# A change to a kernel

A Trainium2 kernel in raw Bass. Each change is traced through the code before it is run; then its result is given, and at the end why.

## The inputs

From the reference program:

~~~python
D_MODEL = 1024
BATCH = 1
SEQ = 256
DEPTH = 1
DEC_BATCH = 8
DEC_SEQ = 4
PAST_LEN = 256
PAGE_SIZE = 128
HEAD_DIM = 64
N_MIXERS = 4
MIX_W = D_MODEL
GROUP_W = MIX_W // N_MIXERS
H_A = GROUP_W // HEAD_DIM
H_B = GROUP_W // HEAD_DIM
H_C = GROUP_W // HEAD_DIM
H_D = GROUP_W // HEAD_DIM
LORA_W = 64
LORA_A = 64
LORA_G = 128
A_PROJ = 3 * GROUP_W + LORA_W + LORA_A + LORA_G
B_PROJ = 3 * GROUP_W + H_B
C_PROJ = 2 * GROUP_W
D_PROJ = 3 * GROUP_W
IN_W = A_PROJ + B_PROJ + C_PROJ + D_PROJ
IN_SPLITS = (A_PROJ, A_PROJ + B_PROJ, A_PROJ + B_PROJ + C_PROJ)
CHUNK = 128
Q_BLOCK = 128
DIL_PATTERNS = ((128, 1), (512, 4), (2048, 16))
DIL_MAX_WINDOW = 2048
N_MEM = 256
CA_HEADS = 4
CA_HEAD_DIM = D_MODEL // CA_HEADS
CA_W = CA_HEADS * CA_HEAD_DIM
PEER_HEADS = 8
PEER_DK = 256
N_KEYS = 128
N_EXPERTS = N_KEYS * N_KEYS
PEER_TOPK = 16
PEER_BLOCK = 128
FORGET_BIAS = 3.0
NORM_EPS = 1e-6
GN_EPS = 64e-5
NEG_INF = -1e30
kernel_name = "hybrid_rwkv7_fox_sgu_dilated_peer_step"
~~~

The reference program's inputs, by name, type and shape:

~~~text
x_prompt: float32 [1, 256, 1024]
x_sample: float32 [8, 4, 1024]
mem_prompt: float32 [1, 256, 1024]
state_a_wkv: float32 [1, 8, 4, 64, 64]
state_a_shift: float32 [1, 8, 1024]
cache_b_k: float32 [1, 20, 128, 4, 64]
cache_b_v: float32 [1, 20, 128, 4, 64]
cache_b_logf: float32 [1, 20, 128, 4]
cache_d_k: float32 [1, 8, 256, 4, 64]
cache_d_v: float32 [1, 8, 256, 4, 64]
cache_mem_k: float32 [1, 8, 256, 4, 256]
cache_mem_v: float32 [1, 8, 256, 4, 256]
page_table: int32 [8, 2]
norm_g: float32 [1, 3, 1024]
w_in: float32 [1, 1024, 3076]
b_f: float32 [1, 4]
a_mu: float32 [1, 1024]
a_w0: float32 [1, 256]
a_w2: float32 [1, 64, 256]
a_a0: float32 [1, 256]
a_a2: float32 [1, 64, 256]
a_g2: float32 [1, 128, 256]
a_kk: float32 [1, 256]
a_ka: float32 [1, 256]
a_rk: float32 [1, 4, 64]
a_lnw: float32 [1, 256]
a_lnb: float32 [1, 256]
c_lng: float32 [1, 256]
c_lnb: float32 [1, 256]
c_ws: float32 [1, 4, 128, 128]
c_bs: float32 [1, 4, 128]
out_g: float32 [1, 1024]
w_out: float32 [1, 1024, 1024]
ca_mem_g: float32 [1, 1024]
ca_wq: float32 [1, 1024, 1024]
ca_wk: float32 [1, 1024, 1024]
ca_wv: float32 [1, 1024, 1024]
ca_wo: float32 [1, 1024, 1024]
peer_wq: float32 [1, 1024, 2048]
peer_keys: float32 [1, 8, 2, 128, 128]
peer_u: float32 [1, 16384, 1024]
peer_v: float32 [1, 16384, 1024]
final_g: float32 [1024]
~~~

## The kernel

This version passes the check below. Parts that the changes do not touch are left out, as marked.

~~~python
from contextlib import ExitStack
import concourse.bass as bass
import numpy as np
from concourse import mybir
ALU = mybir.AluOpType
ACT = mybir.ActivationFunctionType
F32 = mybir.dt.float32
I32 = mybir.dt.int32
U32 = mybir.dt.uint32
X = mybir.AxisListType.X
P = 128
D = 1024
KC = D // P
T = 256
B, Q = 8, 4
TS = B * Q
N = T + TS
TILES = [(0, P), (P, P), (T, TS)]
# ... lines 19 to 23 left out
CH = 32
HEADS, TOPK, NK = 8, 16, 128
# ... lines 26 to 28 left out
BLOCKS = (
    [("w_in", 256 * i, 256, "F") for i in range(6)]
    + [("w_in", 1536, 260, "T"), ("w_in", 1796, 256, "F"), ("w_in", 2052, 256, "T"),
       ("w_in", 2308, 256, "F"), ("w_in", 2564, 256, "F"), ("w_in", 2820, 256, "T")]
    + [("ca_wk", 256 * i, 256, "F") for i in range(4)]
    + [("ca_wv", 256 * i, 256, "T") for i in range(4)]
    + [("w_out", 256 * i, 256, "T") for i in range(4)]
    + [("ca_wq", 256 * i, 256, "F") for i in range(4)]
    + [("ca_wo", 256 * i, 256, "T") for i in range(4)]
    + [("peer_wq", 256 * i, 256, "F") for i in range(8)]
# ... lines 39 to 44 stand in the diff
BQ, BK, CU, DQ, DK = 8, 10, 12, 14, 16
TBV, TLF, TCV, TDV, TW = 0, 256, 260, 516, 772
def linear_units():
    units, last = [], []
    for b, (name, c0, n, form) in enumerate(BLOCKS):
# ... lines 50 to 55 left out
UNITS, LAST = linear_units()
# ... lines 57 to 61 left out
def constants():
# ... lines 63 to 98 left out
        mult = sum(((off >= 0) & (off <= w) & (off % d == 0)) * 1.0 for w, d in DIL)
# ... lines 100 to 107 left out
    cols["iota16"] = np.tile(np.arange(16.0), (P, 1))
# ... lines 109 to 111 left out
    where, at = {}, 0
# ... lines 113 to 116 left out
CONST, CONST_AT = constants()
# ... lines 118 to 124 left out
class Steps:
# ... lines 126 to 128 left out
    def sem(self, name):
        if name not in self.sems:
            self.sems[name] = self.new(name)
            self.order.setdefault(name, [])
        return self.sems[name]
    def inc(self, name, step=None):
        s = self.sem(name)
        self.order[name].append(step)
        return s, 1
    def at(self, name, step):
        s = self.sem(name)
        order = self.known.get(name)
        return s, 1 if order is None else order.index(step) + 1
    def now(self, name):
        return self.sem(name), len(self.order[name])
# ... lines 144 to 151 stand in the diff
    put("const", CONST.shape[1])
    put("cols", NCOLS)
    put("xT", KC, N)
    put("W", RING, KC, WCOLS)
    put("YT", KC, N)
# ... lines 157 to 164 left out
    at[0] = base
    put("hT", 18, N)
    put("hTok", 3, TW)
    at[0] = max(at[0], norms_end)
# ... lines 169 to 200 left out
    end, at[0] = at[0], mix
# ... lines 202 to 218 left out
    mix2, at[0] = at[0], mix
    put("SQ", KC, N)
    put("RS", 4, N)
    at[0] = mix2
    assert at[0] <= nc.sbuf_usable_end, at[0]
    at[0] = max(at[0], end)
    at[0] = base
# ... lines 226 to 231 stand in the diff
    put("MK", KC, MEM)
    put("MV", 2, D)
    put("MR", 4, KC * MEM)
    put("SCx", 2, 256)
# ... lines 236 to 251 stand in the diff
    put("cur2", 2, NK)
    put("cand", TOPK, TOPK)
    put("cand2", TOPK, TOPK)
    put("eq", 2, TOPK, TOPK)
    put("ts", 2, TOPK)
    put("ti", 2, TOPK, dt=U32)
    put("tif", 2, TOPK)
    put("bj", 2, TOPK, dt=U32)
# ... lines 260 to 270 stand in the diff
    with ctx:
        S = Steps(lambda n: ctx.enter_context(nc.semaphore(n)), steps_known)
        M = sbuf_map(nc)
        PS = ctx.enter_context(nc.psum_tensor("ps", [P, 8, 512], F32))
        block = ctx.enter_context(nc.Block())
        program(nc, io, S, M, PS, block)
    return S.order
def program(nc, io, S, M, PS, block):
    inc, at, now = S.inc, S.at, S.now
    def cst(name, rows=P, cols=None):
        a, n = CONST_AT[name]
        return M["const"][0:rows, a:a + (cols or n)]
    def col(name, chunk, p0=0, p1=P):
# ... lines 284 to 288 left out
    xT, W, YT, stat, stage = M["xT"], M["W"], M["YT"], M["stat"], M["stage"]
# ... lines 290 to 296 left out
    rT, kT, vT = hT[:, 0:2, :], hT[:, 2:4, :], hT[:, 4:6, :]
    ORDER = (
        [("lin", b) for b in range(12)] + [("rw_pre", 0), ("lin", 12), ("rw_kk", 0), ("lin", 13), ("lin", 14),
         ("rw_vec", 0), ("rw_tile", 0), ("rw_tile", 1), ("rw_scan", 0), ("rw_tile", 2), ("rw_sample", 0), ("rw_out", 0)]
        + [("lf", 0), ("lin", 15), ("lin", 16), ("lin", 17), ("attn", 0), ("sgu", 0), ("lin", 18), ("lin", 19),
# ... lines 302 to 311 stand in the diff
    def peer_tiles():
        return ((0, 0, 8), (1, 8, 8), (2, 16, 2))
    AUNITS = [(BQ, BK, TBV, 2, h, qb) for h in range(4) for qb in range(2)] \
        + [(DQ, DK, TDV, 6, h, qb) for h in range(4) for qb in range(2)]
    NA = len(AUNITS)
    SC, PT, LFU, lf, soft = (M[k] for k in ("SC", "PT", "LFU", "lf", "soft"))
# ... lines 318 to 321 left out
        for par in range(2):
# ... lines 323 to 343 left out
    def _(sp):
        sp.dma_start(M["x"][:, 0, :], io["x_all"][0:P, :]).then_inc(S.sem("x0_in"), 16)
        sp.dma_start(M["cols"][:], io["cols"]).then_inc(S.sem("cols_in"), 16)
        sp.dma_start(M["const"][:], io["const"]).then_inc(S.sem("const_in"), 16)
        sp.dma_start(M["x"][:, 1, :], io["x_all"][P:T, :]).then_inc(S.sem("x1_in"), 16)
        sp.dma_start(M["x"][0:TS, 2, :], io["x_all"][T:N, :]).then_inc(S.sem("x2_in"), 16)
        for t in range(2):
            sp.dma_start(M["xm"][:, t, :], io["mem_prompt"][t * P:(t + 1) * P, :]).then_inc(S.sem(f"xm{t}_in"), 16)
        def load_block(b):
            name, c0, n, _ = BLOCKS[b]
            if b >= RING:
                sp.wait_ge(S.sem("pe_lin"), LAST[b - RING])
            sp.dma_start(W[:, b % RING, :, 0:n], io[name].rearrange("(k p) n -> p k n", p=P)[:, :, c0:c0 + n])\
                .then_inc(S.sem(f"w{b % RING}_in"), 16)
# ... lines 358 to 364 left out
        for a, n, name in ((0, GW, "c_lng"), (GW, GW, "c_lnb"), (2 * GW, 4, "b_f")):
            sp.dma_start(M["rows"][:, a:a + n], io[name].to_broadcast([P, n])).then_inc(S.sem("rows_in"), 16)
        for b in range(3, 20):
            load_block(b)
        sp.wait_ge(*at("act_lin", ("unit", LAST[11])))
        n_out = 0
        for name, src in (("o_bk", hT[:, BK:BK + 2, :]), ("o_dk", hT[:, DK:DK + 2, :]),
                          ("o_tok0", hTok[:, 0, :]), ("o_tok1", hTok[:, 1, :]), ("o_tok2", hTok[0:TS, 2, :])):
            sp.dma_start(io[name], src).then_inc(S.sem("out_sp"), 16)
# ... lines 374 to 380 left out
        sp.wait_ge(*at("dve_y", "a"))
# ... lines 382 to 389 left out
        sp.wait_ge(*at("dve_sg", ("v", 2)))
# ... lines 391 to 396 left out
        for t, (t0, m) in enumerate(TILES):
            sp.dma_start(X1[0:m, t, :], io["x_all"][t0:t0 + m, :]).then_inc(S.sem("X1_in"), 16)
        for r in range(3):
            sp.dma_start(gr[:, r, :], io["gains"][r:r + 1, :].to_broadcast([P, D])).then_inc(S.sem("gr_in"), 16)
        sp.dma_start(MK[:], io["o_memk"].rearrange("(c p) m -> p c m", p=P)).then_inc(S.sem("mk_in"), 16)
        sp.dma_start(MV[:], io["o_memv"].rearrange("(k p) n -> p k n", p=P)).then_inc(S.sem("mv_in"), 16)
        for b in range(23, 28):
            load_block(b)
        for i in range(2 * B):
            if i >= 4:
# ... lines 407 to 416 stand in the diff
        for t, (t0, m) in enumerate(TILES):
            sp.wait_ge(*at("dve_fin", ("y", t)))
            sp.dma_start(io["o_y"][t0:t0 + m, :], X1[0:m, t, :]).then_inc(S.sem("out_sp"), 16)
        sp.wait_ge(S.sem("out_sp"), 16 * (n_out + 8))
    @block.tensor
    def _(pe):
        mm, tr = nc.tensor.matmul, nc.tensor.transpose
        npose = [0]
        def transposes(kind, t, src, m, done):
            for half in range(2):
# ... lines 427 to 431 left out
                ins.then_inc(*inc(done, npose[0]))
# ... lines 433 to 437 left out
        def linear(b, src="xT"):
            name, c0, n, form = BLOCKS[b]
            pe.wait_ge(S.sem(f"w{b % RING}_in"), 16 * (b // RING + 1))
            w = W[:, b % RING, :, :]
            for u in range(LAST[b - 1] if b else 0, LAST[b]):
                _, cc, nn, t = UNITS[u]
                if u >= 2:
                    dve, count = EVAC[u - 2]
                    pe.wait_ge(S.sem("dve_lin" if dve else "act_lin"), count)
                a = M[src]
                for k in range(KC):
# ... lines 449 to 451 left out
                    else:
                        t0, m = TILES[t]
                        ins = mm(PS[0:m, u % 2, 0:nn], a[:, k, t0:t0 + m], w[:, k, 0:nn],
                                 start=k == 0, stop=k == KC - 1)
                ins.then_inc(*inc("pe_lin", ("unit", u + 1)))
# ... lines 457 to 482 left out
        def rw_tile(t):
            t0, m = TILES[t]
# ... lines 485 to 562 left out
            for i, par, c, h, ph in heads():
                mm(PS[ph, 4, c * m:(c + 1) * m], TOK[0:m, 3, hs(h)], a4t(i), start=True, stop=False,
                   skip_group_check=True)
                ins = mm(PS[ph, 4, c * m:(c + 1) * m], U0n[0:m, hs(h)], a3t(i), start=False, stop=True,
                         skip_group_check=True)
# ... lines 568 to 570 left out
            for cc in range(4):
                bank = (2, 3, 6, 7)[cc]
                rows = slice(CH * cc, CH * cc + CH)
# ... lines 574 to 591 left out
        def rw_sample():
            hs = lambda h: slice(h * HD, (h + 1) * HD)
            pe.wait_ge(*at("dve_rw", ("T", 2)))
            for c in range(2):
                pe.wait_ge(*at("pool_rw", ("x", c)))
                for par in range(2):
                    h, ph, fs = 2 * c + par, slice(HD * par, HD * par + HD), slice(HD * par, HD * par + HD)
                    mm(PS[ph, 2 + c, :], WA[0:TS, 0, hs(h)], XB[:, :, fs], start=True, stop=True,
                       skip_group_check=True)
                    mm(PS[ph, 6 + c, :], TOK[0:TS, 2, hs(h)], XV[:, :, fs], start=True, stop=False,
                       skip_group_check=True)
                    ins = mm(PS[ph, 6 + c, :], TOK[0:TS, 1, hs(h)], XU[:, :, fs], start=False, stop=True,
                             skip_group_check=True)
# ... lines 605 to 631 left out
        def attn():
            for s in range(NA + 2):
                if s < NA:
                    u = s
                    qc, kc, _, _, h, qb = AUNITS[u]
# ... lines 637 to 644 left out
                    if fox:
                        pe.wait_ge(*at("dve_at", ("lfu", u)))
                        ins = mm(ps[:, 0:P], LFU[:, u % 2, 0, :], lstr, start=False, stop=qb == 0,
                                 skip_group_check=True)
                        if qb:
                            ins = mm(ps[:, 0:w], LFU[:, u % 2, 1, :], ones_lstr, start=False, stop=True,
                                     skip_group_check=True)
# ... lines 652 to 659 left out
                if s >= 2:
                    u = s - 2
                    _, _, vc, _, h, qb = AUNITS[u]
# ... lines 663 to 670 left out
        def sgu():
            for t, (t0, m) in enumerate(TILES):
# ... lines 673 to 677 left out
                for i, par, c, h, ph in heads():
                    ins = mm(PS[ph, 2 + t % 2, c * m:(c + 1) * m], VL[0:m, t, h * HD:(h + 1) * HD],
                             M["wm"][:, h, :] if t < 2 else M["wm4"][:, h, :], start=True, stop=True,
                             skip_group_check=True)
                ins.then_inc(*inc("pe_sg", t))
        def sattn():
            for g, (kc, vc) in enumerate(((BK, TBV), (DK, TDV))):
                ps = PS[:, 2 + g, :]
                if g == 0:
# ... lines 687 to 692 left out
                    mm(ps[:, 0:PAST + TS], M["LFN"][:], cst("lf_new_r", TS), start=False, stop=False,
                       skip_group_check=True)
                else:
                    pe.wait_ge(S.sem("dk_in"), 16)
                for b in range(B):
                    rows = slice(32 * (b // 2), 32 * (b // 2) + 32)
# ... lines 699 to 731 left out
        def norm(i):
            for t, (t0, m) in enumerate(TILES):
                pe.wait_ge(*at("dve_nx", (i, t)))
                for half in range(2):
                    bank = 2 + 2 * t + half
                    for j in range(4):
                        k = 4 * half + j
# ... lines 739 to 744 stand in the diff
                if s < nu:
                    h, qb = CUNITS[s]
                    if s == 0:
                        pe.wait_ge(*at("act_lin", ("unit", LAST[27])))
                        pe.wait_ge(S.sem("mk_in"), 16)
                    else:
                        if s >= 2:
                            pe.wait_ge(*at("act_cx", ("p", s - 2)))
# ... lines 753 to 756 left out
                if 1 <= s <= nu:
                    u = s - 1
                    pe.wait_ge(*at("dve_cx", ("p", u)))
                    if u >= 2:
                        pe.wait_ge(*at("act_cx", ("pt", u - 2)))
# ... lines 762 to 764 left out
                if s >= 2:
                    u = s - 2
                    h, qb = CUNITS[u]
                    pe.wait_ge(*at("act_cx", ("pt", u)))
# ... lines 769 to 778 left out
        def scross(_):
            pe.wait_ge(*at("pool_cx", "q"))
            for b in range(B):
                rows = slice(32 * (b // 2), 32 * (b // 2) + 32)
                pe.wait_ge(S.sem(f"mr{b % 4}_in"), 16 * (b // 4 + 1))
# ... lines 784 to 791 left out
            pe.wait_ge(*at("act_cx", "pts"))
            pe.wait_ge(*at("dve_cx", ("o", len(CUNITS) - 1)))
            for b in range(B):
                pe.wait_ge(S.sem(f"mr{b % 4}_in"), 16 * ((b + B) // 4 + 1))
                for c in range(KC):
                    a = b * 16 + c // 2 * Q
                    for kt in range(2):
                        ins = mm(PS[:, 6, (c * B + b) * Q:(c * B + b + 1) * Q],
# ... lines 800 to 829 stand in the diff
                    pe.wait_ge(S.sem("act_dg"), it * TOPK + k + 1)
                    for half in range(2):
                        ins = mm(PS[:, 2 + 2 * t + half, :], dg[:, k % 4, :], VR[:, k % NR, half * 512:(half + 1) * 512],
                                 start=False, stop=False, skip_group_check=True)
                    ins.then_inc(S.sem("v_free"), 1)
            for t, it0, n in peer_tiles():
                if t < 2:
                    with pe.Fori(0, n // 2) as i:
                        for j in range(2):
                            rounds(t, i * 2 + (it0 + j), j)
                else:
                    for j in range(n):
                        rounds(t, it0 + j, j)
            pe.wait_ge(*at("dve_fin", "copy"))
            for half in range(2):
# ... lines 845 to 851 stand in the diff
                if arg == 12:
                    pe.wait_ge(*at("dve_xT", 9))
                if arg == 20:
                    pe.wait_ge(*at("dve_gn", 3))
                elif arg == 28:
                    pe.wait_ge(*at("act_cx", "ys"))
# ... lines 858 to 884 left out
    def _(act):
        A = nc.scalar.activation
        act.wait_ge(S.sem("const_in"), 16)
        for i, (kind, t) in enumerate(NORMS0):
            m = rows_of(kind, t)
            act.wait_ge(S.sem(f"{kind}{t}_in"), 16)
# ... lines 891 to 899 left out
        def evacuate(b):
# ... lines 901 to 903 left out
            for u in range(LAST[b - 1] if b else 0, LAST[b]):
                _, cc, nn, t = UNITS[u]
                c0 = BLOCKS[b][1] + cc
                act.wait_ge(*at("pe_lin", ("unit", u + 1)))
                src, scale = PS[:, u % 2, 0:N], 1.0
                if name == "w_in" and t is None:
                    j = c0 // P if c0 < 1536 else (c0 - 1796) // P + CU if c0 < 2052 else (c0 - 2308) // P + DQ
                    dst = hT[:, j, :]
                    scale = HD ** -0.5 if j in (BQ, BQ + 1, DQ, DQ + 1) else 1.0
# ... lines 913 to 919 stand in the diff
                    dst, src = hTok[0:m, t, off:off + nn], PS[0:m, u % 2, 0:nn]
                else:
                    k = u - LAST[11]
                    dst, src = stage[:, k % 2, :], PS[:, u % 2, 0:256]
                    if k >= 2:
                        act.wait_ge(S.sem(f"out_stage{k % 2}"), 16 * (k // 2))
                ins = A(dst, src, ACT.Copy, scale=scale)
                ins.then_inc(*inc("act_lin", ("unit", u + 1)))
                if 12 <= b < 20:
                    act.wait_ge(*at("act_lin", ("unit", u + 1)))
                    out = io["o_memk"][c0:c0 + P, :] if t is None else io["o_memv"][t * P:(t + 1) * P, c0:c0 + 256]
                    act.dma_start(out, stage[:, k % 2, :]).then_inc(S.sem(f"out_stage{k % 2}"), 16)
        def rw_pre():
# ... lines 933 to 941 left out
            A(gg[:], PS[:, 6:8, 0:N], ACT.Copy).then_inc(*inc("act_rw", "g"))
# ... lines 943 to 949 left out
        def rw_tile(t):
# ... lines 951 to 977 left out
            t0 = TILES[t][0]
# ... lines 979 to 985 left out
        def log_forget():
            act.wait_ge(*at("dve_lf", "x"))
            for step, src, dst, kw in (("abs", 0, 12, {}), ("exp", 12, 12, {"scale": -1.0}), ("ln", 12, 12, {"bias": 1.0})):
                f = {"abs": ACT.Abs, "exp": ACT.Exp, "ln": ACT.Ln}[step]
                A(soft[:, dst:dst + 12], soft[:, src:src + 12], f, **kw).then_inc(*inc("act_lf", step))
                act.wait_ge(*now("act_lf"))
        def attn():
            for s in range(NA + 1):
                if s < NA:
                    w = P * (AUNITS[s][5] + 1)
                    act.wait_ge(*at("dve_at", ("sc", s)))
                    A(SC[:, s % 2, 0:w], SC[:, s % 2, 0:w], ACT.Exp, bias=soft[:, 24 + s % 2:25 + s % 2],
                      accum_out=soft[:, 26 + s % 2:27 + s % 2]).then_inc(*inc("act_at", ("p", s)))
# ... lines 999 to 1006 left out
        def sgu():
            act.wait_ge(*at("dve_y", "a"))
# ... lines 1009 to 1012 left out
            for t, (t0, m) in enumerate(TILES):
                act.wait_ge(*at("dve_sg", ("var", t)))
                A(soft[0:m, 44 + t:45 + t], soft[0:m, 38 + t:39 + t], ACT.Sqrt, scale=1.0 / GW,
                  bias=cst("eps", m, 1)).then_inc(*inc("act_sg", ("rms", t)))
        def sattn():
            for g in range(2):
                act.wait_ge(*at("dve_sa", ("sc", g)))
                A(SS[:, g, :], SS[:, g, :], ACT.Exp, bias=soft[:, 48 + g:49 + g], accum_out=soft[:, 50 + g:51 + g])\
                    .then_inc(*inc("act_sa", ("p", g)))
            for g in range(2):
                act.wait_ge(*at("pe_sa", ("pt", g)))
                A(PTs[:, g, 0:2, :].rearrange("p a b -> p (a b)"), PS[:, 4 + g, 0:2 * P], ACT.Copy)
                A(PTs[0:TS, g, 2, :], PS[0:TS, 4 + g, 2 * P:3 * P], ACT.Copy).then_inc(*inc("act_sa", ("pt", g)))
# ... lines 1026 to 1032 stand in the diff
                A(M["RS"][:, g, :], PS[:, 2 + g, 0:N], ACT.Sqrt, scale=1.0 / GW, bias=cst("eps")[:, 0:1])\
                    .then_inc(*inc("act_gn", ("rms", g)))
        def norm(i):
            for t, (t0, m) in enumerate(TILES):
                act.wait_ge(S.sem("dve_lin"), 12 * i + 10 + t)
                A(XN[0:m, t, :], X1[0:m, t, :], ACT.Square, accum_out=softx[0:m, t:t + 1]).then_inc(*inc("act_nq", (i, t)))
            for t, (t0, m) in enumerate(TILES):
# ... lines 1040 to 1042 left out
            for t, (t0, m) in enumerate(TILES):
                for half in range(2):
                    act.wait_ge(*at("pe_nx", (i, t, half)))
                    A(xT[:, 4 * half:4 * half + 4, t0:t0 + m],
                      PS[:, 2 + 2 * t + half, :].rearrange("p (k m) -> p k m", k=4)[:, :, 0:m], ACT.Copy)\
                        .then_inc(*inc("act_nx", (i, t, half)))
        def cross(_):
            nu = len(CUNITS)
            for s in range(nu + 1):
                if s < nu:
# ... lines 1053 to 1055 left out
                    A(SCx[:, s % 2, :], PS[:, 2 + s % 2, 0:MEM], ACT.Exp, bias=softx[:, 8 + s % 2:9 + s % 2],
                      accum_out=softx[:, 10 + s % 2:11 + s % 2]).then_inc(*inc("act_cx", ("p", s)))
                if s >= 1:
# ... lines 1059 to 1062 left out
                    A(PTx[:, u % 2, :, :].rearrange("p a b -> p (a b)"), PS[:, 4 + u % 2, 0:2 * P], ACT.Copy)\
                        .then_inc(*inc("act_cx", ("pt", u)))
        def scross(_):
            act.wait_ge(*at("dve_cx", "mxs"))
            A(SSx[:], PS[:, 2, 0:MEM], ACT.Exp, bias=softx[:, 16:17], accum_out=softx[:, 17:18])\
                .then_inc(*inc("act_cx", "p_s"))
            act.wait_ge(*at("pe_cx", "pts"))
            A(PTy[:].rearrange("p a b -> p (a b)"), PS[:, 4, 0:2 * P], ACT.Copy).then_inc(*inc("act_cx", "pts"))
# ... lines 1071 to 1081 stand in the diff
                  accum_out=M["gs"][:, 2 + par:3 + par]).then_inc(S.sem("act_g"), 1)
                act.wait_ge(S.sem("u_free"), it * TOPK + NR + TOPK)
                A(M["gl"][:, par, :], M["act"][:, par, :], ACT.Gelu).then_inc(S.sem("act_gl"), 1)
                act.wait_ge(S.sem("dve_w"), it + 1)
                for k in range(TOPK):
                    act.wait_ge(S.sem("v_free"), it * TOPK + (k + NR - 3))
                    A(dg[:, k % 4, :], ident, ACT.Copy, scale=M["wv"][:, par, k:k + 1]).then_inc(S.sem("act_dg"), 1)
            def finish(t):
                src = PS[:, 2 + 2 * t:4 + 2 * t, :] if t < 2 else PS[0:TS, 0:2, :]
                m = TILES[t][1]
                if t < 2:
                    act.wait_ge(S.sem("v_free"), NR + P * (t + 1))
                else:
                    act.wait_ge(*at("pe_fin", "sum"))
                A(XN[0:m, t, :].rearrange("p (a b) -> p a b", a=2), src, ACT.Square,
                  accum_out=M["gs"][0:m, 4 + t:5 + t]).then_inc(*inc("act_fin", ("sq", t)))
                act.wait_ge(*now("act_fin"))
                A(M["gs"][0:m, 8 + t:9 + t], M["gs"][0:m, 4 + t:5 + t], ACT.Sqrt, scale=1.0 / D, bias=cst("eps", m, 1))\
                    .then_inc(*inc("act_fin", ("rms", t)))
            for t, it0, n in peer_tiles():
                if t < 2:
                    with act.Fori(0, n // 2) as i:
                        for j in range(2):
# ... lines 1105 to 1114 stand in the diff
            elif stage_name in EXTRA:
                EXTRA[stage_name](arg)
            elif stage_name == "lf":
                log_forget()
            elif stage_name == "attn":
# ... lines 1120 to 1138 left out
    def _(dve):
        V = nc.vector
        for i, (kind, t) in enumerate(NORMS0):
            m = rows_of(kind, t)
            dve.wait_ge(*at("act_rms", i))
            V.reciprocal(stat[0:m, 16 + i:17 + i], stat[0:m, 8 + i:9 + i]).then_inc(*inc("dve_rstd", i))
        dve.wait_ge(S.sem("cols_in"), 16)
        def feature_major(n, src_xn, kind, t, dst, gain, done):
            m = rows_of(kind, t)
            t0 = TILES[t][0]
            for half in range(2):
                dve.wait_ge(*at("pe_xT", n + half))
                V.tensor_tensor(dst[:, 4 * half:4 * half + 4, t0:t0 + m],
                                xpose_bank(n + half).rearrange("p (k m) -> p k m", k=4)[:, :, 0:m],
                                colb(gain, 4 * half, 4 * half + 4, m), ALU.mult).then_inc(*inc(done, n + half))
# ... lines 1154 to 1165 left out
        def link(ins, sem="dve_seq", step=None):
            ins.then_inc(*inc(sem, step))
            dve.wait_ge(*now(sem))
        TT = V.tensor_tensor
        STT = V.scalar_tensor_tensor
# ... lines 1171 to 1219 left out
        def rw_tile(t):
            t0, m = TILES[t]
# ... lines 1222 to 1239 left out
            for par in range(2):
                src = PS[0:m, 6 + par, 0:2 * m].rearrange("p (c s) -> p c s", c=2)
# ... lines 1242 to 1266 left out
            for cc in range(4):
# ... lines 1268 to 1273 left out
                last = t0 + cc * CH + CH - 1
# ... lines 1275 to 1277 left out
        def rw_scan():
            for n in range(8):
                dve.wait_ge(*at("pe_rw", ("st", n)))
                for c in range(2):
                    last = n * CH + CH - 1
# ... lines 1283 to 1334 left out
        def attn():
            for s in range(NA + 2):
                if s < NA:
                    qc, _, _, _, h, qb = AUNITS[s]
# ... lines 1339 to 1364 left out
                if s >= 2:
                    u = s - 2
                    _, _, _, yc, h, qb = AUNITS[u]
# ... lines 1368 to 1402 left out
        def sattn():
            dve.wait_ge(S.sem("pt_in"), 16)
            link(V.tensor_scalar(M["idx"][:], M["pt"][:], float(PAGE), cst("prow"), ALU.mult, ALU.add), "dve_sa", "idx")
# ... lines 1406 to 1424 left out
            for g, yc in enumerate((2, 6)):
                dve.wait_ge(*at("pe_sa", ("o", g)))
                for par in range(2):
                    ph = slice(HD * par, HD * par + HD)
                    for c in range(2):
                        ins = V.tensor_copy(YT[ph, yc + c, T:N].rearrange("p (b q) -> p b q", q=Q),
# ... lines 1431 to 1438 stand in the diff
                link(V.reciprocal(M["RS"][:, g, :], M["RS"][:, g, :]))
                for j in range(2):
                    k = 2 * g + j
                    ins = STT(YT[:, k, :], YT[:, k, :], col("gout", k), M["RS"][:, g, :], ALU.mult, ALU.mult)
                ins.then_inc(*inc("dve_gn", g))
        def linear_add(b):
# ... lines 1445 to 1448 left out
            for u in range(LAST[b - 1], LAST[b]):
                _, cc, nn, t = UNITS[u]
                m, c0 = TILES[t][1], BLOCKS[b][1]
                dve.wait_ge(*at("pe_lin", ("unit", u + 1)))
                x = X1[0:m, t, c0:c0 + nn]
                TT(x, x, PS[0:m, u % 2, 0:nn], ALU.add).then_inc(S.sem("dve_lin"), 1)
        def norm(i):
# ... lines 1456 to 1462 left out
        def cross(_):
            nu = len(CUNITS)
            for s in range(nu + 2):
# ... lines 1466 to 1469 left out
                if 1 <= s <= nu:
                    u = s - 1
                    dve.wait_ge(*at("act_cx", ("p", u)))
# ... lines 1473 to 1482 left out
        def scross(_):
            dve.wait_ge(*at("pe_mr", ("k", B - 1)))
            V.tensor_reduce(softx[:, 16:17], PS[:, 2, 0:MEM], X, ALU.max, negate=True).then_inc(*inc("dve_cx", "mxs"))
            dve.wait_ge(*at("act_cx", "p_s"))
# ... lines 1487 to 1499 stand in the diff
                for c in range(2):
                    ins = V.max(ts[:, c, 0:8], cur[:, c, :])
                then(ins)
                for c in range(2):
                    V.max_index(ti[:, c, 0:8], ts[:, c, 0:8], cur[:, c, :])
                    ins = V.match_replace(cur2[:, c, :], ts[:, c, 0:8], cur[:, c, :], -3e38)
                then(ins)
                for c in range(2):
                    ins = V.max(ts[:, c, 8:16], cur2[:, c, :])
                then(ins)
                for c in range(2):
                    V.max_index(ti[:, c, 8:16], ts[:, c, 8:16], cur2[:, c, :])
                then(TT(cand[:], ts[:, 0, :].unsqueeze(2).to_broadcast([P, TOPK, TOPK]),
                        ts[:, 1, :].unsqueeze(1).to_broadcast([P, TOPK, TOPK]), ALU.add))
                V.tensor_copy(tif[:], ti[:])
                flat, flat2 = (a[:].rearrange("p a b -> p (a b)") for a in (cand, cand2))
                then(V.max(bs[:, par, 0:8], flat))
                V.max_index(bj[:, 0, 0:8], bs[:, par, 0:8], flat)
                then(V.match_replace(flat2, bs[:, par, 0:8], flat, -3e38))
                then(V.max(bs[:, par, 8:16], flat2))
                then(V.max_index(bj[:, 0, 8:16], bs[:, par, 8:16], flat2))
                V.tensor_scalar(bji[:, 0, :], bj[:, 0, :], 4, None, ALU.logical_shift_right)
                then(V.tensor_scalar(bji[:, 1, :], bj[:, 0, :], 15, None, ALU.bitwise_and))
                then(V.tensor_copy(bjf[:], bji[:]))
                for c in range(2):
                    ins = TT(eq[:, c, :, :], bjf[:, c, :].unsqueeze(2).to_broadcast([P, TOPK, TOPK]),
                             cst("iota16").unsqueeze(1).to_broadcast([P, TOPK, TOPK]), ALU.is_equal)
                then(ins)
                for c in range(2):
# ... lines 1529 to 1540 stand in the diff
                    ins.then_inc(S.sem("dve_loop"), 1)
# ... lines 1542 to 1563 stand in the diff
                        for j in range(2):
                            body(i * 2 + (it0 + j), j, XN[:, t, :])
# ... lines 1566 to 1582 stand in the diff
                EXTRA[stage_name](arg)
            elif stage_name == "lf":
                log_forget()
            elif stage_name == "attn":
                attn()
            elif stage_name == "sgu":
# ... lines 1589 to 1608 left out
    def _(pool):
        G = nc.gpsimd
        pool.wait_ge(*at("dve_xn", ("xm", 1)))
        pool.wait_ge(*at("act_lin", ("unit", 1)))
        G.memset(MT[:], 0.0)
        G.memset(ST[:, 0, :, :], 0.0).then_inc(*inc("pool_rw", "zero"))
# ... lines 1615 to 1623 left out
        pool.wait_ge(*at("dve_y", "a"))
        G.memset(QB[:], 0.0).then_inc(*inc("pool_sa", "z"))
        pool.wait_ge(*now("pool_sa"))
# ... lines 1627 to 1634 left out
        pool.wait_ge(*now("pool_sa"))
        pool.wait_ge(*at("dve_sa", "idx"))
        for name, dst, pool_rows, width in (("glf_in", M["lfg"][:], "lf_pool", 4), ("gath_in", KTB[:], "k_pool", 256),
                                            ("gv_in", VB[:], "v_pool", 256)):
# ... lines 1639 to 1645 left out
        G.memset(QX[:], 0.0).then_inc(*inc("pool_cx", "z"))
        pool.wait_ge(*now("pool_cx"))
        pool.wait_ge(*at("act_lin", ("unit", LAST[27])))
        for c in range(KC):
            for par in range(2):
# ... lines 1651 to 1676 stand in the diff
    import concourse.bacc as bacc
    from concourse.bass_utils import run_bass_kernel_spmd
    f = {k: np.asarray(v) for k, v in inputs.items()}
    ins, outs = {}, {}
    ins["x_all"] = np.concatenate([f["x_prompt"].reshape(T, D), f["x_sample"].reshape(TS, D)])
# ... lines 1682 to 1688 left out
        ins[k] = f[k][0]
# ... lines 1690 to 1723 left out
        io = {}
# ... lines 1725 to 1730 left out
    for _ in range(2):
# ... lines 1732 to 1750 left out
~~~

## The check

Each version is built for the chip and then run in the instruction-level simulator with its race detector on. The run must end, and the outputs must be finite and agree with the reference within bounds. A version can fail by a data race, a semaphore race, a deadlock, NaN or inf, wrong values, a read of memory that it has not written, or a refusal by the build. The simulator fills memory that was never written with NaN and refuses most reads of bytes that still belong to an earlier tile.

## Change 1, to the kernel above

~~~diff
--- before.py
+++ after.py
@@ -39,6 +39,7 @@
 )
 RING = 3
 NR = 8
+AHEAD = 4
 NIT = 18
 LINKS = 15
 WCOLS = 260
@@ -144,8 +145,10 @@
 def sbuf_map(nc):
     m = {}
     at = [(nc.sbuf_base + 63) // 64 * 64]
+    places = {}
     def put(name, *shape, dt=F32, rows=P):
         size = int(np.prod(shape)) * 4
+        places[name] = at[0]
         m[name] = nc.alloc_sbuf_tensor_at(name, [rows, *shape], dt, offset=at[0])
         at[0] += (size + 63) // 64 * 64
         return m[name]
@@ -226,6 +229,7 @@
     put("X1", 3, D)
     put("XN", 3, D)
     put("gr", 3, D)
+    put("softx", 64)
     peer = at[0]
     put("hX", KC, N)
     put("QX", B, KC, 32)
@@ -236,16 +240,11 @@
     put("PTx", 2, 2, P)
     put("SSx", 256)
     put("PTy", 2, P)
-    put("softx", 64)
     assert at[0] <= nc.sbuf_usable_end, at[0]
     at[0] = peer
     put("UR", NR, D)
-    v0 = at[0]
     put("VR", NR, D)
-    vend, at[0] = at[0], v0
-    put("qP", 16, N)
     put("keys", 16, NK)
-    at[0] = max(at[0], vend)
     put("SA", NIT, 2, NK)
     put("dg", 4, P)
     put("cur", 2, NK)
@@ -260,11 +259,17 @@
     put("bji", 2, TOPK, dt=U32)
     put("bjf", 2, TOPK)
     put("ef", 2, TOPK)
-    put("idxp", 2, TOPK, dt=U32)
+    put("idxu", 2, TOPK, dt=U32)
+    put("idxv", 2, TOPK, dt=U32)
     for name in ("bs", "ge", "act", "gl", "wv"):
         put(name, 2, TOPK)
     put("gs", 16)
     assert at[0] <= nc.sbuf_usable_end, at[0]
+    at[0] = places["YT"]
+    put("qPa", KC, N)
+    at[0] = places["const"] + 4 * CONST_AT["m_ab"][0]
+    put("qPb", KC, N)
+    assert at[0] <= places["const"] + 4 * CONST_AT["iota16"][0]
     return m
 def build(nc, io, steps_known=None):
     ctx = ExitStack()
@@ -302,10 +307,13 @@
            ("sattn", 0), ("gnorm", 0)]
         + [("lin", b) for b in range(20, 24)] + [("norm", 0)] + [("lin", b) for b in range(24, 28)]
         + [("cross", 0), ("scross", 0)] + [("lin", b) for b in range(28, 32)] + [("norm", 1)]
-        + [("lin", b) for b in range(32, 40)] + [("peer", 0)])
+        + [("lin", 32), ("score", 0), ("lin", 33)]
+        + [s for h in range(1, 7) for s in (("lin", 33 + h), ("score", h))] + [("score", 7), ("peer", 0)])
     X1, XN, gr, hX, QX, MK, MV, MR, SCx, PTx, SSx, PTy, softx = (
         M[k] for k in ("X1", "XN", "gr", "hX", "QX", "MK", "MV", "MR", "SCx", "PTx", "SSx", "PTy", "softx"))
-    UR, VR, qP, keys, SA, dg = (M[k] for k in ("UR", "VR", "qP", "keys", "SA", "dg"))
+    UR, VR, keys, SA, dg = (M[k] for k in ("UR", "VR", "keys", "SA", "dg"))
+    def qP(chunk):
+        return M["qPa" if chunk < KC else "qPb"][:, chunk % KC, :]
     CUNITS = [(h, qb) for h in range(4) for qb in range(2)]
     def x_of_block(b):
         return "xT" if b < 12 or 24 <= b < 28 or b >= 32 else "xmT" if b < 20 else "YT"
@@ -407,10 +415,12 @@
                 j = i - 4
                 sp.wait_ge(*at("pe_mr", ("k", j) if j < B else ("v", j - B)))
             sp.dma_start(MR[:, i % 4, :], io["mk_s" if i < B else "mv_s"][i % B]).then_inc(S.sem(f"mr{i % 4}_in"), 16)
-        for b in range(28, 40):
+        for b in range(28, 31):
             load_block(b)
         sp.wait_ge(*at("act_cx", "ys"))
         sp.dma_start(keys[:], io["keysT"]).then_inc(S.sem("keys_in"), 16)
+        for b in range(31, 40):
+            load_block(b)
         sp.wait_ge(*at("dve_nx", (1, 2)))
         for g in range(4):
             sp.dma_start(gr[32 * g:32 * g + 32, 0, :], XN[0:TS, 2, :]).then_inc(S.sem("xs_in"), 16)
@@ -739,6 +749,8 @@
                         ins = tr(PS[:, bank, j * P:j * P + m], XN[0:m, t, k * P:(k + 1) * P], ident[0:m, 0:m])
                     ins.then_inc(*inc("pe_nx", (i, t, half)))
             pe.wait_ge(*at("act_nx", (i, 2, 1)))
+            if i == 1:
+                residual([0, 1]).then_inc(S.sem("v_free"), NR)
         def cross(_):
             nu = len(CUNITS)
             for s in range(nu + 2):
@@ -800,30 +812,30 @@
                                  MR[:, b % 4, kt * D + c * P:kt * D + (c + 1) * P], PTy[:, kt, a:a + Q],
                                  start=kt == 0, stop=kt == 1)
                 ins.then_inc(*inc("pe_mr", ("v", b)))
-        def peer(_):
-            pe.wait_ge(*at("act_lin", ("unit", LAST[39])))
-            pe.wait_ge(S.sem("keys_in"), 16)
-            for it in range(NIT):
-                if it >= 2:
-                    pe.wait_ge(*at("act_s", it - 2))
-                for c in range(2):
-                    if it < 16:
-                        t, h = it // 8, it % 8
-                        ins = mm(PS[:, it % 2, c * NK:(c + 1) * NK], qP[:, 2 * h + c, t * P:(t + 1) * P],
-                                 keys[:, 2 * h + c, :], start=True, stop=True)
-                    else:
-                        for g in range(4):
-                            h = 2 * g + it - 16
-                            ins = mm(PS[32 * g:32 * g + 32, it % 2, c * NK:(c + 1) * NK], qP[:, 2 * h + c, T:N],
-                                     keys[:, 2 * h + c, :], start=True, stop=True, skip_group_check=True)
-                ins.then_inc(*inc("pe_s", it))
-            pe.wait_ge(*at("act_nx", (1, 2, 1)))
-            for t in range(3):
+        def residual(tiles):
+            for t in tiles:
                 m = TILES[t][1]
                 for half in range(2):
                     ins = mm(PS[:, 2 + 2 * t + half, :], ident[0:m, :], X1[0:m, t, half * 512:(half + 1) * 512],
                              start=True, stop=False, skip_group_check=True)
-            ins.then_inc(S.sem("v_free"), NR)
+            return ins
+        def score(h):
+            if h == 0:
+                pe.wait_ge(S.sem("keys_in"), 16)
+            else:
+                pe.wait_ge(S.sem("act_s"), h)
+            pe.wait_ge(*at("act_lin", ("unit", LAST[32 + h])))
+            for c in range(2):
+                for t in range(2):
+                    mm(PS[:, 6, (2 * t + c) * NK:(2 * t + c + 1) * NK], qP(2 * h + c)[:, t * P:(t + 1) * P],
+                       keys[:, 2 * h + c, :], start=True, stop=True)
+                rows = slice(32 * (h // 2), 32 * (h // 2) + 32)
+                ins = mm(PS[rows, 7, c * NK:(c + 1) * NK], qP(2 * h + c)[:, T:N], keys[:, 2 * h + c, :],
+                         start=True, stop=True, skip_group_check=True)
+            ins.then_inc(S.sem("pe_s"), 1)
+        def peer(_):
+            pe.wait_ge(S.sem("act_s"), NIT)
+            residual([2])
             def rounds(t, it, j):
                 for k in range(TOPK):
                     pe.wait_ge(S.sem(f"v{k % NR}_in"), (it * (TOPK // NR) + k // NR + 1) * 16)
@@ -845,7 +857,7 @@
                 ins = mm(PS[0:TS, half, :], cst("groupsum"), M["VR"][:, 0, half * 512:(half + 1) * 512],
                          start=True, stop=True)
             ins.then_inc(*inc("pe_fin", "sum"))
-        EXTRA = {"norm": norm, "cross": cross, "scross": scross, "peer": peer}
+        EXTRA = {"norm": norm, "cross": cross, "scross": scross, "score": score, "peer": peer}
         pe.wait_ge(*at("dve_xT", 5))
         for stage_name, arg in ORDER:
             if stage_name == "lin":
@@ -913,7 +925,7 @@
                 elif name == "ca_wq":
                     dst, scale = hX[:, c0 // P, :], 256 ** -0.5
                 elif name == "peer_wq":
-                    dst = qP[:, c0 // P, :]
+                    dst = qP(c0 // P)
                 elif name == "w_in":
                     m = TILES[t][1]
                     off = {1536: TBV, 2052: TCV, 2820: TDV}[c0]
@@ -1026,7 +1038,7 @@
         def gnorm():
             act.wait_ge(*at("dve_y", "d"))
             for g, done in enumerate(("a", "b", "c", "d")):
-                act.wait_ge(*at("dve_y", done))
+                act.wait_ge(*(at("dve_sg", ("y", 2)) if done == "c" else at("dve_y", done)))
                 A(M["SQ"][:, 2 * g:2 * g + 2, :], YT[:, 2 * g:2 * g + 2, :], ACT.Square).then_inc(*inc("act_gn", ("sq", g)))
             for g in range(4):
                 act.wait_ge(*at("pe_gn", g))
@@ -1071,11 +1083,13 @@
             act.wait_ge(*at("pe_mr", ("v", B - 1)))
             A(YT[:, :, T:N], PS[:, 6, 0:KC * TS].rearrange("p (c m) -> p c m", c=KC), ACT.Copy)\
                 .then_inc(*inc("act_cx", "ys"))
+        def score(h):
+            act.wait_ge(S.sem("pe_s"), h + 1)
+            rows = slice(32 * (h // 2), 32 * (h // 2) + 32)
+            A(SA[rows, 16 + h % 2, :, :].rearrange("p a b -> p (a b)"), PS[rows, 7, 0:2 * NK], ACT.Copy)
+            A(SA[:, h:h + 9:8, :, :].rearrange("p t a b -> p t (a b)"), PS[:, 6, :].rearrange("p (t n) -> p t n", t=2),
+              ACT.Copy).then_inc(S.sem("act_s"), 1 if h < 7 else NIT - 7)
         def peer(_):
-            for it in range(NIT):
-                act.wait_ge(*at("pe_s", it))
-                A(SA[:, it, :, :].rearrange("p a b -> p (a b)"), PS[:, it % 2, 0:2 * NK], ACT.Copy)\
-                    .then_inc(*inc("act_s", it))
             def weights(it, par):
                 act.wait_ge(S.sem("topk_done"), it + 1)
                 A(M["ge"][:, par, :], M["bs"][:, par, :], ACT.Exp, bias=M["gs"][:, par:par + 1],
@@ -1105,10 +1119,10 @@
                             weights(i * 2 + (it0 + j), j)
                 else:
                     for j in range(n):
+                        finish(j)
                         weights(it0 + j, j)
-            for t in range(3):
-                finish(t)
-        EXTRA = {"norm": norm, "cross": cross, "scross": scross, "peer": peer}
+            finish(2)
+        EXTRA = {"norm": norm, "cross": cross, "scross": scross, "score": score, "peer": peer}
         for stage_name, arg in ORDER:
             if stage_name == "lin":
                 evacuate(arg)
@@ -1431,8 +1445,6 @@
                                             PS[ph, 6 + g, c * 64:(c + 1) * 64].rearrange("p (b x) -> p b x", b=B)
                                             [:, :, Q * par:Q * par + Q])
                 link(ins, "dve_y", "bd"[g])
-                if g == 0:
-                    V.memset(soft[:, 60:61], 0.0).then_inc(*inc("dve_y", "c"))
         def gnorm():
             for g in range(4):
                 dve.wait_ge(*at("act_gn", ("rms", g)))
@@ -1487,13 +1499,13 @@
             link(V.reciprocal(softx[:, 18:19], softx[:, 17:18]))
             V.tensor_scalar(SSx[:], SSx[:], softx[:, 18:19], None, ALU.mult).then_inc(*inc("dve_cx", "ps"))
         def peer(_):
-            cur, cur2, cand, cand2, eq, ts, ti, tif, bj, bji, bjf, ef, idxp, bs, gs = (
+            cur, cur2, cand, cand2, eq, ts, ti, tif, bj, bji, bjf, ef, idxu, idxv, bs, gs = (
                 M[k] for k in ("cur", "cur2", "cand", "cand2", "eq", "ts", "ti", "tif", "bj", "bji", "bjf", "ef",
-                               "idxp", "bs", "gs"))
+                               "idxu", "idxv", "bs", "gs"))
             linked = dve.alloc_register("linked")
-            dve.wait_ge(*at("act_lin", ("unit", LAST[39])))
+            dve.wait_ge(*at("act_cx", "ys"))
             V.memset(gs[:], 0.0).then_inc(S.sem("u_free"), NR)
-            def topk(n, par, then, used=None):
+            def topk(n, par, then):
                 dve.wait_ge(S.sem("act_s"), n + 1)
                 then(V.tensor_copy(cur[:].rearrange("p a b -> p (a b)"),
                                    SA[:].rearrange("p n a b -> p (n a b)")[:, bass.ds(n * 2 * NK, 2 * NK)]))
@@ -1529,12 +1541,10 @@
                     ins = TT(eq[:, c, :, :], eq[:, c, :, :], tif[:, c, :].unsqueeze(1).to_broadcast([P, TOPK, TOPK]), ALU.mult)
                 then(ins)
                 then(V.tensor_reduce(ef[:], eq[:], X, ALU.add))
-                if used is not None:
-                    dve.wait_ge(S.sem("v_free"), used)
                 V.tensor_scalar(gs[:, par:par + 1], bs[:, par, 0:1], -1.0, None, ALU.mult)
-                STT(idxp[:, par, :], ef[:, 0, :], float(NK), ef[:, 1, :], ALU.mult, ALU.add)\
+                STT(idxu[:, par, :], ef[:, 0, :], float(NK), ef[:, 1, :], ALU.mult, ALU.add)\
                     .then_inc(S.sem("topk_done"), 1)
-            def body(it, par, x, more=True):
+            def body(it, par, x, last=False):
                 local = [0]
                 def then(ins):
                     local[0] += 1
@@ -1542,22 +1552,35 @@
                     dve.reg_mov(linked, it * LINKS + local[0])
                     dve.wait_ge(S.sem("keys_in"), 16)
                     dve.wait_ge(S.sem("dve_loop"), linked)
+                if last:
+                    then = link
                 for k in range(TOPK):
                     dve.wait_ge(S.sem(f"u{k % NR}_in"), (it * (TOPK // NR) + k // NR + 1) * 16)
                     V.tensor_tensor_reduce(out=UR[:, k % NR, :], in0=UR[:, k % NR, :], in1=x, scale=1.0, scalar=0.0,
                                            op0=ALU.mult, op1=ALU.add, accum_out=M["act"][:, par, k:k + 1])\
                         .then_inc(S.sem("u_free"), 1)
-                if more:
-                    topk(it + 1, 1 - par, then, it * TOPK + NR)
+                dve.wait_ge(S.sem("v_free"), it * TOPK + 1)
+                V.tensor_copy(idxv[:, par, :], idxu[:, par, :])
                 dve.wait_ge(S.sem("act_gl"), it + 1)
                 V.reciprocal(gs[:, 12 + par:13 + par], gs[:, 2 + par:3 + par])
                 then(TT(M["wv"][:, par, :], M["ge"][:, par, :], M["gl"][:, par, :], ALU.mult))
-                if more:
-                    assert local[0] == LINKS, local[0]
                 V.tensor_scalar(M["wv"][:, par, :], M["wv"][:, par, :], gs[:, 12 + par:13 + par], None, ALU.mult)\
                     .then_inc(S.sem("dve_w"), 1)
+                if not last:
+                    topk(it + 2, par, then)
+                    assert local[0] == LINKS, local[0]
+            def finish(t):
+                m = TILES[t][1]
+                dve.wait_ge(*at("act_fin", ("rms", t)))
+                src = PS[:, 2 + 2 * t:4 + 2 * t, :] if t < 2 else PS[0:TS, 0:2, :]
+                link(V.reciprocal(gs[0:m, 14:15], gs[0:m, 8 + t:9 + t]))
+                ins = STT(X1[0:m, t, :].rearrange("p (a b) -> p a b", a=2), src, gs[0:m, 14:15],
+                          gr[0:m, 2, :].rearrange("p (a b) -> p a b", a=2), ALU.mult, ALU.mult)
+                ins.then_inc(*inc("dve_fin", ("y", t)))
+                dve.wait_ge(*now("dve_fin"))
             dve.wait_ge(*now("dve_seq"))
-            topk(0, 0, link)
+            for n in range(2):
+                topk(n, n, link)
             for t, it0, n in peer_tiles():
                 if t < 2:
                     with dve.Fori(0, n // 2) as i:
@@ -1566,17 +1589,11 @@
                 else:
                     dve.wait_ge(S.sem("xs_in"), 16 * 4)
                     for j in range(n):
-                        body(it0 + j, j, gr[:, 0, :], more=j == 0)
+                        body(it0 + j, j, gr[:, 0, :], last=True)
+                        finish(j)
             dve.wait_ge(S.sem("v_free"), NR + NIT * TOPK)
             V.tensor_copy(VR[:, 0, :].rearrange("p (a b) -> p a b", a=2), PS[:, 6:8, :]).then_inc(*inc("dve_fin", "copy"))
-            for t, (t0, m) in enumerate(TILES):
-                dve.wait_ge(*at("act_fin", ("rms", t)))
-                src = PS[:, 2 + 2 * t:4 + 2 * t, :] if t < 2 else PS[0:TS, 0:2, :]
-                link(V.reciprocal(gs[0:m, 14:15], gs[0:m, 8 + t:9 + t]))
-                ins = STT(X1[0:m, t, :].rearrange("p (a b) -> p a b", a=2), src, gs[0:m, 14:15],
-                          gr[0:m, 2, :].rearrange("p (a b) -> p a b", a=2), ALU.mult, ALU.mult)
-                ins.then_inc(*inc("dve_fin", ("y", t)))
-                dve.wait_ge(*now("dve_fin"))
+            finish(2)
         EXTRA = {"norm": norm, "cross": cross, "scross": scross, "peer": peer, "lin": linear_add}
         for stage_name, arg in ORDER:
             if stage_name in EXTRA:
@@ -1651,26 +1668,36 @@
                 a = par * 16 + c // 2 * Q
                 ins = G.tensor_copy(QX[:, par::2, c, a:a + Q], hX[:, c, T:N].rearrange("p (b q) -> p b q", q=Q)[:, par::2, :])
         ins.then_inc(*inc("pool_cx", "q"))
-        pool.wait_ge(*at("act_s", NIT - 1))
+        pool.wait_ge(*at("act_cx", "ys"))
         free_slots = pool.alloc_register("free_slots")
-        def gathers(it, par):
-            pool.wait_ge(S.sem("topk_done"), it + 1)
-            for name, ring, free in (("u", UR, "u_free"), ("v", VR, "v_free")):
-                for k in range(TOPK):
-                    pool.reg_mov(free_slots, it * TOPK + (k + 1))
-                    pool.wait_ge(S.sem("keys_in"), 16)
-                    pool.wait_ge(S.sem(free), free_slots)
-                    G.indirect_dma_start(ring[:, k % NR, :], None, io[f"peer_{name}"],
-                                         bass.IndirectOffsetOnAxis(ap=M["idxp"][:, par, k:k + 1], axis=0))\
-                        .then_inc(S.sem(f"{name}{k % NR}_in"), 16)
-        for t, it0, n in peer_tiles():
-            if t < 2:
-                with pool.Fori(0, n // 2) as i:
-                    for j in range(2):
-                        gathers(i * 2 + (it0 + j), j)
-            else:
-                for j in range(n):
-                    gathers(it0 + j, j)
+        def gather(name, it, k, par):
+            ring, idx = (UR, M["idxu"]) if name == "u" else (VR, M["idxv"])
+            pool.reg_mov(free_slots, it * TOPK + (k + 1))
+            pool.wait_ge(S.sem("keys_in"), 16)
+            pool.wait_ge(S.sem(f"{name}_free"), free_slots)
+            G.indirect_dma_start(ring[:, k % NR, :], None, io[f"peer_{name}"],
+                                 bass.IndirectOffsetOnAxis(ap=idx[:, par, k:k + 1], axis=0))\
+                .then_inc(S.sem(f"{name}{k % NR}_in"), 16)
+        def gathers(it, par, left=2):
+            for k in range(TOPK):
+                if k + AHEAD == TOPK and left == 2:
+                    pool.wait_ge(S.sem("topk_done"), it + 3)
+                if k + AHEAD < TOPK and left >= 1:
+                    gather("u", it + 1, k + AHEAD, 1 - par)
+                elif k + AHEAD >= TOPK and left == 2:
+                    gather("u", it + 2, k + AHEAD - TOPK, par)
+                if k == 0:
+                    pool.wait_ge(S.sem("dve_w"), it + 1)
+                gather("v", it, k, par)
+        for n in range(TOPK + AHEAD):
+            if n % TOPK == 0:
+                pool.wait_ge(S.sem("topk_done"), n // TOPK + 1)
+            gather("u", n // TOPK, n % TOPK, n // TOPK)
+        with pool.Fori(0, (NIT - 2) // 2) as i:
+            for j in range(2):
+                gathers(i * 2 + j, j)
+        for j in range(2):
+            gathers(NIT - 2 + j, j, left=1 - j)
 def feature_columns(a):
     return np.ascontiguousarray(np.asarray(a, np.float32).reshape(-1, P).T)
 def kernel(**inputs):
~~~

### Trace

1. Hunks in order.
   - `AHEAD = 4` is new, and `places` records offsets.
   - `softx` moves in front of `peer`. `keys` no longer shares bytes with `VR`.
   - `idxp` splits into `idxu` and `idxv`. `qPa` lies over `YT`, `qPb` over `const` from `m_ab` to `iota16`.
   - `ORDER` interleaves `score` stages with blocks 32 to 39.
   - SP loads `keys` after block 30.
   - PE: `residual([0, 1])` (banks 2-5) runs at the end of norm 1, `score` uses banks 6 and 7, and `residual([2])` runs in `peer`.
   - ACT: the gnorm wait for "c" changes, `score` fills `SA`, and `finish` is interleaved.
   - DVE: the "c" memset goes, `topk` runs two ahead, `idxv` is a copy, and `finish` is interleaved.
   - Pool: u gathers run ahead of v gathers.

2. Space. Formerly `qP` 18432 + `keys` 8192 = 26624 bytes fitted inside `VR`'s 32768. Now `keys` adds 8192, `softx` 256 and `idxv` 256 or less, so growth is under 9 KiB. The sizes of `const`, `cols` and the hidden puts are left out, so no total can be formed.

3. Does `qPa` destroy a live `YT`? Its last readers are blocks 28-31 on PE. Chunk 0 is written by ACT after `pe_lin` of block 32's unit, and matmuls complete in order. Both are `KC*N`, 9216 bytes. Closed.

4. Does `qPb` destroy live constants? Chunk 8 is first written for block 36, after all mixers and norm 1. Constants still read then are `ident`, `eps`, `groupsum` and `iota16`. The assert keeps `iota16` clear. The order of the other three is in left-out lines, so this stays undecided. Earlier mask readers are ordered through X1, norm 1, `dve_nx` and `pe_lin`.

5. Early use of the peer region. hX..PTy take 9216+3*8192+32768+2048*2+1024*2 = 72704 bytes. UR+VR are 65536 and `keys` runs to 73728, so `SA` lies beyond the cross buffers. `keys` and the gathers wait on `("act_cx","ys")`, which waits for `("v", B-1)`, the last PE read of MR and PTy. `softx`, still used in norm 1, now sits in front of `peer`. Closed.

6. Stage order: lin 32, score 0, lin 33, then lin 34, score 1, ..., lin 39, score 6, score 7. Score h reads chunks 2h and 2h+1, which is block 32+h. All eight blocks appear. SP: block 31 waits for block 28, and PE block 28 waits for `ys`, which does not need block 31. No cycle.

7. Score layout. Bank 6 holds (2t+c)*128, and ACT reads it as t by 256 into `SA[:, h:h+9:8]`, slots h and h+8 (7 and 15 for h=7). Sample rows 32*(h//2) go to slot 16+h%2, matching the old h = 2g+it-16. Partition starts are 0/32/64/96. `act_s` goes 1..7, then +11 = 18. `topk(n)` for n<8 waits n+1; for n=8 it waits 9, met only at 18. The row copy precedes the incrementing copy on strict-FIFO ACT.

8. PSUM. Score 0 writes banks 6 and 7 after `act_nx (1,2,1)`. Score h waits `act_s >= h`, so ACT has finished reading. Linear uses banks 0 and 1. Does a `start=True` clear the residual bits? The Trainium skill's PSUM page limits the clear to one bank and the written quadrants. Banks 2-5 get only the residual before the rounds. `residual([2])` follows `act_s >= 18` and is the last `start=True` in banks 6 and 7. The bits of all 128 partitions are set because `ident[0:m, :]` has 128 columns.

9. v_free and u_free. The residual adds 8, and rounds add one each. ACT's dg wait it*16+k+5 means the matmul four back is done. `finish(0)` waits 136, `finish(1)` 264, which are 128 and 256 rounds plus 8.

10. Gather order. The prologue issues n=0..19: u(0,0..15), u(1,0..3). n=19 needs u_free 20, hence 12 reads of body 0, available once `topk(0)` and `topk(1)` are done. gathers(0) issues u(1,4..15), then u(2,0..3) after `topk_done >= 3`, which body 0 gives. gathers(15) issues u(17,0..3) with `topk_done >= 18`. gathers(16) with left=1 issues u(17,4..15), and gathers(17) none. Ring order stays consecutive, so the `u{k}_in` counts hold.

11. Deadlock? Body it waits `v_free >= 16it+1`, meaning round (it-1, 8) is done. It needs v(it-1,8), issued in gathers(it-1) after u(it,12), which needs read (it,5). DVE makes all 16 reads first; u(it,15) comes at k=11, after v(it-1,10), which needs round (it-1,3) done. ACT feeds those rounds after `dve_w >= it`, given by body it-1. For it=0 the wait is 1 against 8. No cycle.

12. Index buffers. `topk(it+2)` overwrites `idxu[par]` after body it waited for every u(it) landing. `idxv[par]` is rewritten when 16it-7 rounds are done, past the end of it-2 at 16it-16. v gathers wait `dve_w >= it+1`, incremented after the copy. The copy's source was written two topks earlier, with linked waits between.

13. Parity buffers. `topk(it+2)` writes `bs[par]` and `gs[par]` after `act_gl >= it+1`; ACT's Exp precedes the Gelu. ACT refills `ge` after `topk_done >= it+3`, later than body it's read. `wv[par]` is rewritten after all rounds of it-2. The link count is unchanged at 15 per body, with wv's link first, so `it*15+local` matches. The last two bodies use `link`.

14. Interleaved finish. ACT `finish(0)` precedes weights(16), and body 16 then meets `act_gl`. XN tiles 0 and 1 were last read in bodies 7 and 15, covered by ACT's u_free waits. DVE reads banks 2-3 or 4-5 while PE writes later banks. `dve_fin` order is y0, y1, copy, y2, each addressed by step name. ACT `finish(2)` waits for `sum`, which waits for `copy`, issued after finish(1).

15. The gnorm wait names `("dve_sg", ("y", 2))`. That increment is left out. The removed "c" was only a marker after sgu on DVE, and no other printed line waits for it.

16. Weighing: no printed line gives a fault. What remains is space, the constants' order and the hidden step name. The riskiest new access is the rewriting of `idxu[par]` and `idxv[par]` with gathers running ahead, closed by the `u{k}_in` waits and `dve.wait_ge(S.sem("v_free"), it * TOPK + 1)`. The forecast is a pass.

Verdict before the run: it passes the check (chance of passing: 82 in 100).

### Result

The version passed the check.

## Why change 1 passed

A near version read memory that it had not written, or went out of bounds:

~~~text
RuntimeError: Attempt to read data for sbuf tensor keys_136 (id: 93) accessed memory that's potentially conflicting with
  - softx_133 (line 152, 
~~~

From that version to this one:

~~~diff
--- before.py
+++ after.py
@@ -230,4 +230,5 @@
     put("XN", 3, D)
     put("gr", 3, D)
+    put("softx", 64)
     peer = at[0]
     put("hX", KC, N)
@@ -240,5 +241,4 @@
     put("SSx", 256)
     put("PTy", 2, P)
-    put("softx", 64)
     assert at[0] <= nc.sbuf_usable_end, at[0]
     at[0] = peer
@@ -1589,8 +1589,7 @@
                 else:
                     dve.wait_ge(S.sem("xs_in"), 16 * 4)
-                    finish(0)
                     for j in range(n):
                         body(it0 + j, j, gr[:, 0, :], last=True)
-                    finish(1)
+                        finish(j)
             dve.wait_ge(S.sem("v_free"), NR + NIT * TOPK)
             V.tensor_copy(VR[:, 0, :].rearrange("p (a b) -> p a b", a=2), PS[:, 6:8, :]).then_inc(*inc("dve_fin", "copy"))
~~~

The place most likely to break is `softx`, because the change gives `keys` its own bytes and loads them early. From `peer`, `UR` and `VR` take 65536 bytes, so `keys` covers 65536 to 73728. In its old place, behind `PTy`, `softx` would start at 9216 + 3*8192 + 32768 + 2*2048 + 2*1024 = 72704. That is 7168 bytes into `keys`, the start of chunk 14.

SP loads `keys` after `act_cx` step "ys", but `norm(1)` comes later and still writes `softx[0:m, t:t + 1]` through `accum_out`. No wait holds the load of `keys` back until `norm(1)` has finished. `put("softx", 64)` before `peer = at[0]` puts it outside the overlay. The near version lacks that line, and its message names exactly this pair, `keys` read against `softx`.

In the kernel before the change, `keys` stood behind `qP`, at 51200 to 59392, clear of 72704. `softx` then lay under `SA`, which was filled only after block 39.

The deciding rule comes from the code and the message: bytes overlaid on a buffer may be filled only after that buffer's last use of those bytes. The other cross buffers under `keys` (`MR`, `SCx`, `PTx`, `SSx`, `PTy`) are finished at "ys". The moved `finish` calls have no part in the message.

On a chip. No chip run of this version is shown, and a pass in the simulator leaves that open.

The trace in hindsight. The forecast was right. Step 5 decided it: it added 72704 and 73728 and noted that `softx` is "still used in norm 1" and now sits in front of `peer`.

Step 11 is false in two places. "needs read (it,5)": `u(it,12)` waits for `u_free` 16it+13, less 8 is 16it+5 reads, so the last is (it,4). "needs round (it-1,3) done": `v(it-1,10)` waits for 16(it-1)+11, less 8 is 3 rounds, so the last is (it-1,2). The absence of a cycle stands.

Steps 2, 4 and 15 left open the space total, the place of `ident`, `eps` and `groupsum`, and the step `("y", 2)`, all on left-out lines. The pass settles these for the build and the simulator.

To carry over. When a buffer in an overlaid region is enlarged, moved or filled earlier, add up its byte range and list every older buffer beneath it, small scratch included, with that buffer's last use against the new first write.
